# A change to a kernel

A Trainium2 kernel in Tile. Each change is traced through the code before it is run; then its result is given, and at the end why.

## The inputs

From the reference program:

~~~python
D_MODEL = 2048
BATCH = 1
SEQ = 256
DEPTH = 1
GRID_W = 64
GM_GROUPS = 8
GM_HEAD = 128
GM_WIDTH = GM_GROUPS * GM_HEAD
CHUNK = 128
NA_HEADS = 16
NA_HEAD_DIM = 64
NA_WIDTH = NA_HEADS * NA_HEAD_DIM
NA_KR = 8
NA_KC = 16
N_BRANCH = 2
IN_COLS = 2 * GM_WIDTH + 3 * NA_WIDTH + N_BRANCH * D_MODEL
D_FF = 5504
CONV_W = 3
RMS_EPS = 1e-6
LN_EPS = 1e-5
NEG_INF = -1e30
kernel_name = "hybrid_gmlp_natten_convffn_encoder"
_drawn_inputs = setup_inputs
def setup_inputs(seed: int = 0) -> dict:
    key = jax.random.key(seed)
    ks = jax.random.split(key, 17)
    f32 = jnp.float32
    n = lambda k, s: jax.random.normal(k, s, f32)
    return {
        "x": n(ks[0], (BATCH, SEQ, D_MODEL)),
        "norm_mix": 1.0 + 0.1 * n(ks[1], (DEPTH, D_MODEL)),
        "w_in": n(ks[2], (DEPTH, D_MODEL, IN_COLS)) * D_MODEL ** -0.5,
        "gm_ln_g": 1.0 + 0.1 * n(ks[3], (DEPTH, GM_WIDTH)),
        "gm_ln_b": 0.01 * n(ks[4], (DEPTH, GM_WIDTH)),
        "gm_w_s": n(ks[5], (DEPTH, GM_GROUPS, CHUNK, CHUNK)) * CHUNK ** -0.5,
        "gm_b_s": 1.0 + 0.1 * n(ks[6], (DEPTH, GM_GROUPS, CHUNK)),
        "na_rpb": 0.5 * n(ks[7], (DEPTH, NA_HEADS, 2 * NA_KR - 1, 2 * NA_KC - 1)),
        "w_branch": n(ks[8], (DEPTH, GM_WIDTH + NA_WIDTH, D_MODEL)) * GM_WIDTH ** -0.5,
        "w_out": n(ks[9], (DEPTH, D_MODEL, D_MODEL)) * D_MODEL ** -0.5,
        "norm_ffn": 1.0 + 0.1 * n(ks[10], (DEPTH, D_MODEL)),
        "w_up": n(ks[11], (DEPTH, D_MODEL, 2 * D_FF)) * D_MODEL ** -0.5,
        "conv_k": n(ks[12], (DEPTH, CONV_W, 2 * D_FF)) * CONV_W ** -0.5,
        "conv_b": 0.01 * n(ks[13], (DEPTH, 2 * D_FF)),
        "w_down": n(ks[14], (DEPTH, D_FF, D_MODEL)) * D_FF ** -0.5,
        "norm_final": 1.0 + 0.1 * n(ks[15], (D_MODEL,)),
    }
def setup_inputs(seed=0):
    import zlib
    import numpy as np
    out = dict(_drawn_inputs(seed))
    spreads = {}
    factors = {'gm_ln_b': 8.0, 'conv_b': 8.0}
    for name, (base, spread) in spreads.items():
        noise = np.random.default_rng([zlib.crc32(name.encode()), seed]).standard_normal(out[name].shape)
        drawn = base * np.exp(spread * noise) if base else spread * noise
        out[name] = __import__('jax').numpy.asarray(drawn.astype(out[name].dtype))
    for name, factor in factors.items():
        out[name] = (out[name] * factor).astype(out[name].dtype)
    return out
~~~

## The kernel

This version passes the check below. Parts that the changes do not touch are left out, as marked.

~~~python
from contextlib import ExitStack
import concourse.bass as bass
import concourse.tile as tile
from concourse import mybir
from concourse._compat import with_exitstack
from concourse.masks import make_identity
F32 = mybir.dt.float32
BF16 = mybir.dt.bfloat16
F32R = mybir.dt.float32r
AF = mybir.ActivationFunctionType
OP = mybir.AluOpType
AX = mybir.AxisListType
PSUM = bass.MemoryType.PSUM
T = 256
D = 2048
NT = T // 128
KD = D // 128
GMW = 1024
GMG = 8
HEADS = 16
NAW = 1024
DFF = 5504
NF = DFF // 128
IN_COLS = 2 * GMW + 3 * NAW + 2 * D
U0, V0, Q0, K0, VA0, GA0, GB0 = 0, 1024, 2048, 3072, 4096, 5120, 7168
RPB_R, RPB_C = 15, 31
NEG = -1e30
ROWS = T // 64
NBLK = 4
WIN = 32
WIN0 = (0, 8, 24, 32)
UNION = 40
HPG = 4
RUN = (ROWS - 1) * RPB_C + WIN
RMS_EPS = 1e-6
LN_EPS = 1e-5
LOAD_AHEAD = 5
SPLIT_AHEAD = 3
WAKE = 9
V_QUADS, V_ORDER = ((5,), (0, 1, 6, 7, 8, 9, 10, 11, 12, 13, 2, 3, 4, 5, 14, 15))
VA_QUADS, VA_ORDER = ((2, 4, 6), (6, 7, 0, 1, 2, 3, 10, 11, 4, 5, 14, 15, 12, 13, 8, 9))
X_TURN = ((0, 0), (3, 1), (4, 2), (5, 3), (1, 4), (2, 5), (6, 6), (7, 9))
SPLIT_TO = (2, 4, 4, 7, 8, 8, 11, 12, 12)
STATS_AT, NORM_AT, LN_AT, LATE_AT, ATTN_AT = ((7, 8, 10, 11, 13, 14, 15, 16), 17, 31, 33, 2)
LOAD_ROWS, LOAD_WS, LOAD_LN, LOAD_LATE = ((8, 11, 14, 17), 30, (24, 26, 28), 20)
GELU_AT = (21, 18)
X_SUMS = ((1, 5, 6), (2, 12, 13), (6, 18, 19))
# ... lines 48 to 59 stand in the diff
OUT_QUADS = ((1, 2, 3, 4, 5),) * 2
OUT_ORDER = ((10, 11, 0, 1, 6, 7, 2, 3, 8, 9, 4, 5, 12, 13, 14, 15),) * 2
OUT_SET = 3
OUT_JOB = (10, (15, 15, 15, 15), (17, 20))
OUT_SPLIT = ({3: (16, 14), 4: (5, 5)}, {3: (12, 10), 4: (12, 10)})
TURN_X2 = (13, 1)
Y_GAP = 224
PAD = 16
DOWN_PAIRS = (3, 5, 6, 7, 9, 10, 11, 13, 14, 15, 17, 18, 19)
DOWN_QUADS = (DOWN_PAIRS, (2, 4, 5, 6, 8, 9, 10, 12, 13, 14, 16, 17, 18))
DOWN_SPLIT = (6, 10, 14, 18)
DOWN_JOBS = ((1, 3), (5, 7), (9, 11), (13, 17))
FIN_AT = 36
@with_exitstack
def trunk_kernel(ctx, tc, x, x_t, vecs, w_in, ln_g, ln_b, w_st, b_s, rpb, w_branch, w_out, w_up, w_down,
                 norm_final, out):
    nc = tc.nc
    ctx.enter_context(tc.manual_schedule())
    def pool(name, side="left", bufs=1, space=None):
        kw = {} if space is None else {"space": space}
        st = ExitStack()
        p = st.enter_context(tc.tile_pool(name=name, bufs=bufs, side=side, reuse_waits="tile", **kw))
        return p, st
    def keep(name, side="left", bufs=1, space=None):
        p, st = pool(name, side, bufs, space)
        ctx.push(st)
        return p
    psum = keep("psum", bufs=8, space=PSUM)
    const = keep("const")
    wpool = keep("weights")
    tmp = keep("tmp")
    hpool = keep("hT")
    turns, turns_st = pool("turns")
    turns = {"p": turns}
    ypool, y_st = pool("yT", "right")
    junk = tmp.tile([128, 512], F32, name="junk")
    def bank():
        return psum.tile([128, 512], F32, name="bank")
    pieces = []
    def plan(src, row0, nk, blocks):
        first = len(pieces)
        for k in range(0, nk, 2):
            pieces.append((src, row0 + k * 128, min(2, nk - k), blocks, 128 * src.shape[-1]))
        return first
    def plan_wide(src, row0, order, c0):
        first = len(pieces)
        for k in order:
            pieces.append((src, row0 + k * 128, 2, (c0, 512, 1, 0), 512))
        return first
    raw, split_t = {}, {}
    whole, units, halved = {}, {}, set()
    n_loaded = [0]
    n_split = [0]
    def load_to(n):
        while n_loaded[0] < min(n, len(pieces)):
            i = n_loaded[0]
            n_loaded[0] += 1
            if i in preload:
                for f in preload[i]:
                    f()
            src, r0, kn, (c0, cn, nb, cs), step = pieces[i]
            if i in halved:
                kn = 1
            w = wpool.tile([128, 2, 512], F32, name="wraw", bufs=LOAD_AHEAD)
            ld = src.shape[-1]
            if i == 0:
                for k in range(kn):
                    nc.sync.dma_start(w[:, k, :cn], src[r0:r0 + 128, c0 + k * step:c0 + k * step + cn])
            elif nb == 1:
                nc.sync.dma_start(
                    w[:, :kn, :cn],
                    bass.AP(tensor=src.tensor, offset=src.offset + r0 * ld + c0,
                            ap=[[ld, 128], [step, kn], [1, cn]]))
            else:
                for b in range(nb):
                    nc.sync.dma_start(
                        w[:, :kn, b * cn:(b + 1) * cn],
                        bass.AP(tensor=src.tensor, offset=src.offset + r0 * ld + c0 + b * cs,
                                ap=[[ld, 128], [step, kn], [1, cn]]))
            raw[i] = w
            if i in whole:
                whole[i] = w
    def split_to(n):
        while n_split[0] < min(n, len(pieces)):
# ... lines 144 to 150 left out
            def part(k):
                nc.scalar.activation(h[:, k, :m], w[:, k, :m], AF.Copy)
                nc.vector.tensor_sub(l[:, k, :m], w[:, k, :m], h[:, k, :m].bitcast(F32))
            if i in units:
                part(slice(0, units[i]))
            elif i == 1:
                part(slice(0, 1))
                part(slice(1, 2))
            elif i:
                part(slice(0, kn))
            else:
                part(slice(0, 1))
                x_split(1)
                part(slice(1, 2))
# ... lines 165 to 167 left out
    def at(i, f):
        tasks.setdefault(i, []).append(f)
# ... lines 170 to 188 left out
    def spread_products(g, ps, i, h, l):
        kind, n0, nk, m, acts, done = g
        k0 = 2 * (i - n0)
        def high(k):
            for b, p in enumerate(ps):
                nc.tensor.matmul(p, h[:, k - k0, b * 128:(b + 1) * 128], acts(k), start=k == 0, stop=k == nk - 1)
        def low(k):
            for b, p in enumerate(ps):
# ... lines 197 to 208 left out
    def products(g, ps, i, b, h, l):
        kind, n0, nk, m, acts, done = g
        k0 = 2 * (i - n0)
        for kk in range(min(2, nk - k0)):
            k = k0 + kk
            a = acts(k)
            st, sp = k == 0, k == nk - 1
# ... lines 216 to 218 left out
            nc.tensor.matmul(p, xh, h[:, kk, :m], start=st, stop=False)
# ... lines 220 to 222 left out
    def run_group(g, by_block=0):
# ... lines 224 to 226 left out
        ps = None
        for i in range(n0, n1 - by_block):
            begin(i)
            h, l = split_t.pop(i)
            if ps is None:
                ps = [bank() for _ in range(nblk)]
# ... lines 233 to 246 left out
    def wide(src, row0, order, c0, acts, quads, room, done, sums=None, stored=None, split=None, late=False, lead=4, behind=()):
        n0 = plan_wide(src, row0, order, c0)
        boxes = {}
        for q in quads:
# ... lines 251 to 266 left out
            halves = late and q == quads[0]
            at(i - 3, lambda i=i, b=b, halves=halves: weight_sums(i, b, room, halves))
            if halves:
                at(i - 2, lambda b=b: b.pop("rest")())
            at(i - (1 if q in behind else 2), lambda b=b: weight_sums_split(b, room))
        return ("wide", n0, order, acts, quads, boxes, done)
    def sum_acts_at(i, j, box, pair, room, name, early=False):
        at(i, lambda: act_sums(pair(), box, room, early))
        at(j, lambda: act_sums_split(box, room, name))
    def triple(p, x, h, l, st, sp, **kw):
        xh, xl = x
        nc.tensor.matmul(p, xh, h, start=st, stop=False, **kw)
        nc.tensor.matmul(p, xl, h, start=False, stop=False, **kw)
        nc.tensor.matmul(p, xh, l, start=False, stop=sp, **kw)
    def act_blocks(w, a11, a21, a12, a22):
        s3, n1, p2, s4 = (w[:, n * 128:(n + 1) * 128] for n in range(4))
        nc.vector.tensor_sub(s3, a11, a21)
        nc.vector.tensor_sub(n1, a22, a21)
        nc.vector.tensor_add(p2, n1, a11)
        nc.vector.tensor_sub(s4, a12, p2)
    def act_sums(a, box, room, early):
        w = room("f", F32)
        f = w[:, 0].rearrange("p (k t) -> p k t", k=2)
        if early:
            for kk in range(2):
                nc.scalar.activation(f[:, kk], xr[:, 2 * a + kk], AF.Copy, scale=gmix[:, 2 * a + kk:2 * a + kk + 1])
        else:
            nc.vector.tensor_add(f, a[:, :, 0, :].bitcast(F32), a[:, :, 1, :].bitcast(F32))
        act_blocks(w[:, 1], *(f[:, k, t * 128:(t + 1) * 128] for k in range(2) for t in range(2)))
        box["w"] = w
    def turned_sums(q, box):
        f, w = mg["f", q], out_sums_room("f", F32)
        act_blocks(w[:, 1], *(f[:, n * 128:(n + 1) * 128] for n in range(4)))
        box["w"] = w
    def act_sums_split(box, room, name):
        w = box.pop("w")
        o = room(name, F32R)
        nc.scalar.activation(o[:, 0], w[:, 1], AF.Copy)
        nc.vector.tensor_sub(o[:, 1], w[:, 1], o[:, 0].bitcast(F32))
        box["s"], box["tile"] = sums_of(o), o
    def sums_of(o):
        return [(o[:, 0, n * 128:(n + 1) * 128], o[:, 1, n * 128:(n + 1) * 128]) for n in range(4)]
    def weight_sums(i, box, room, halves=False):
        r0, r1 = whole.pop(i), whole.pop(i + 1)
        t13, t24 = room("t13", F32), room("t24", F32)
        box["w"] = (t13, t24)
        def rest():
            nc.vector.tensor_add(t24[:, 1], t13[:, 0], r1[:, 1])
            nc.vector.tensor_add(t24[:, 0], r1[:, 0], t24[:, 1])
        nc.vector.tensor_add(t13[:, 0], r0[:, 0], r0[:, 1])
        nc.vector.tensor_add(t13[:, 1], r0[:, 1], r1[:, 1])
        if halves:
            box["rest"] = rest
        else:
            rest()
    def weight_sums_split(box, room):
        u = []
        for name, t in zip(("13", "24"), box.pop("w")):
            h, l = room("h" + name, F32R), room("l" + name, F32R)
            nc.scalar.activation(h, t, AF.Copy)
            nc.vector.tensor_sub(l, t, h.bitcast(F32))
            u.append((h, l))
        split_sums(box, u)
    def split_sums(box, u):
        box["t"] = {1: [x[:, 0] for x in u[0]], 3: [x[:, 1] for x in u[0]],
                    2: [x[:, 1] for x in u[1]], 4: [x[:, 0] for x in u[1]]}
    def run_wide(g, tail=0):
        kind, n0, order, acts, quads, boxes, done = g
        n1 = n0 + len(order)
        P = C = None
        begun = set()
        def first(t, c):
            new = (t, c) not in begun
            begun.add((t, c))
            return new
        def x_of(k, t):
            a = acts(k)
            return a[:, 0, t * 128:(t + 1) * 128], a[:, 1, t * 128:(t + 1) * 128]
        def plain(i, t, c):
            h, l = split_t[i]
            added = tail and (t, c) == (NT - 1, 1)
            kw = {"skip_group_check": True} if added else {}
            triple(C[t][c], x_of(order[i - n0], t), h[:, c], l[:, c], first(t, c), i == n1 - 1, **kw)
# ... lines 350 to 356 stand in the diff
                for t, c in ((0, 0), (0, 1), (1, 0), (1, 1)) if i > 1 else ((0, 0), (1, 0), (0, 1), (1, 1)):
                    plain(i, t, c)
                split_t.pop(i)
                continue
# ... lines 361 to 367 stand in the diff
                triple(C[0][0], x_of(k1, 0), h1[:, 0], l1[:, 0], first(0, 0), False)
                triple(C[0][1], boxes[q]["acts"]["s"][3], h1[:, 1], l1[:, 1], first(0, 1), False)
                split_t.pop(i)
                split_t.pop(i + 1)
                continue
            S, W = boxes[q]["acts"]["s"], boxes[q]["t"]
            triple(P[1], S[1], *W[1], st, sp)
            triple(P[3], S[0], *W[3], st, sp)
            triple(P[2], S[2], *W[2], st, sp)
            triple(C[1][0], x_of(k1, 1), *W[4], first(1, 0), False)
            if sp:
                done[0](P, i)
        if not tail:
            done[1](C, n1)
            return
        for t in range(NT):
            for c in range(2):
                for i in range(n1 - tail, n1):
                    if t == 0 and c == 0:
                        begin(i)
                    plain(i, t, c)
                done[1](C, t, c)
    def finish_tasks():
        i = cur[0] + 1
        while any(tasks.values()):
            run_tasks(i)
            i += 1
    idle = hpool.tile([128, 2 * 2 * T * 2], BF16, name="h7")
    nc.vector.memset(idle[:, :512], 1.0)
    ident = const.tile([128, 128], F32)
    make_identity(nc, ident)
    xin, xin_st = pool("xin")
    xs = xin.tile([128, NT, D], F32)
    xall = xin.tile([128, KD + KD * T], F32, name="xr")
    gmix, xr = xall[:, :KD], xall[:, KD:].rearrange("p (k t) -> p k t", t=T)
    def load_x(c0, n):
        nc.sync.dma_start(xs[:, :, c0:c0 + n],
                          bass.AP(tensor=x.tensor, offset=x.offset + c0, ap=[[D, 128], [128 * D, NT], [1, n]]))
    def load_xt(k, n, queue=None):
        c = slice(KD + k * T if k else 0, KD + (k + n) * T)
        (queue or nc.sync).dma_start(xall[:, c], x_t[:, c])
    const.tile([128, PAD], F32, name="pad")
    gffn = const.tile([128, KD], F32)
    ck = const.tile([128, 4, 2 * NF], F32)
    load_xt(0, 1, nc.scalar)
    load_xt(1, 1, nc.scalar)
    def load_late():
        nc.sync.dma_start(gffn, vecs[:, :KD])
        nc.sync.dma_start(ck.rearrange("p a b -> p (a b)"), vecs[:, KD:])
    def load_ws():
        nc.sync.dma_start(gm_pool["wsT"], w_st)
    one = const.tile([128, 1], F32)
    nc.vector.memset(one, 1.0)
    def sqrt_ready():
        nc.scalar.activation(one, one, AF.Sqrt)
    sqrt_ready()
    wake = bank()
    def keep_awake(n):
        for _ in range(n):
            nc.tensor.matmul(wake, idle[:, :128], idle[:, :512], start=True, stop=True)
    keep_awake(WAKE)
    def root(name, ssum, n, eps):
        a, r, s = (const.tile([128, ssum.shape[-1]], F32, name=f"{name}_{c}") for c in "ars")
        nc.vector.tensor_scalar(a, ssum, 1.0 / n, float(eps), op0=OP.mult, op1=OP.add)
        nc.scalar.activation(s, a, AF.Sqrt)
        return a, r, s
    def rstd(name, ssum, n, eps):
        return inverse(*root(name, ssum, n, eps))
    def inverse(a, r, s):
        nc.vector.reciprocal(r, s)
        nc.vector.tensor_mul(s, r, r)
        nc.vector.tensor_mul(s, s, a)
        nc.vector.tensor_scalar(s, s, -0.5, 1.5, op0=OP.mult, op1=OP.add)
        nc.vector.tensor_mul(r, r, s)
        return r
    def bcast_cols(r):
        rb = const.tile([128, T], F32, name="rb")
        p = bank()
        for t in range(NT):
            nc.tensor.matmul(p[:, t * 128:(t + 1) * 128], r[:, t:t + 1].to_broadcast([128, 128]), ident,
                             start=True, stop=True)
        nc.scalar.activation(rb, p[:, :T], AF.Copy)
        return rb
    def split_pair(p, dsts, gs):
        for kk in range(2):
            nc.scalar.activation(dsts[kk][:, 0, :], p[:, kk * T:(kk + 1) * T], AF.Copy,
                                 scale=1.0 if gs is None else gs[:, kk:kk + 1])
        for kk in range(2):
            hi, lo, v = dsts[kk][:, 0, :].bitcast(F32), dsts[kk][:, 1, :], p[:, kk * T:(kk + 1) * T]
            if gs is None:
# ... lines 458 to 460 left out
    def split_plain(p, dst):
        nc.scalar.activation(dst[:, 0, :], p, AF.Copy)
# ... lines 463 to 471 left out
    def x_split(k):
        a, g = xT[k], gmix[:, k:k + 1]
        if k:
            nc.scalar.activation(a[:, 0, :], xr[:, k], AF.Copy, scale=g)
# ... lines 476 to 485 left out
    def open_y():
        late = [n for *_, w, o in GATE_SUMS for n in (w, o)]
# ... lines 488 to 494 left out
        at(Y_LATE, rest)
# ... lines 496 to 498 left out
    def post_sums(P, x, spare):
        p1, p5, p6, p7 = P
        (x11, x12), (x21, x22) = x
        nc.scalar.activation(x11, p1, AF.Copy)
# ... lines 503 to 510 left out
    def ev_v_sums(P, i):
        def go():
            v = gm_pool["v"] = [gm_pool["p"].tile([128, GMW], F32, name=f"vg{t}") for t in range(NT)]
            gm_pool["v4"] = [[v[t][:, c * 512:(c + 1) * 512] for c in range(2)] for t in range(NT)]
            post_sums(P, gm_pool["v4"], junk)
        at(i + 1, go)
    def ev_v(ps, i):
        add_sums(ps, gm_pool["v4"])
        su = gm_pool["sum"] = const.tile([128, NT], F32, name="vsum")
# ... lines 520 to 525 left out
    def ln_stats():
        i = cur[0]
        nm = const.tile([128, NT], F32, name="nmu")
        s2 = const.tile([128, NT], F32, name="vs2")
        s4 = const.tile([128, NT, 2], F32, name="vs4")
        nr = const.tile([128, NT], F32, name="nmr")
# ... lines 532 to 570 left out
    def combine(ps):
        outs = []
        bs = []
        for p in ps:
            t = turns["p"].tile([128, T], F32, name="tb", bufs=3)
            nc.scalar.activation(t, p[:, T:], AF.Copy)
# ... lines 577 to 582 left out
    def mix(g):
        end_mix()
        p = bank()
# ... lines 586 to 596 left out
    def ev_va_sums(P, i):
        def go():
            va = at_pool["va"] = [first_room(n, F32) for n in ("t13", "t24")]
            at_pool["va4"] = [[v[:, c] for c in range(2)] for v in va]
            post_sums(P, at_pool["va4"], junk)
        at(i + 1, go)
    def ev_va(ps, i):
        add_sums(ps, at_pool["va4"])
        va = at_pool["va"]
        def scale():
            for t in range(NT):
                nc.scalar.activation(va[t], va[t], AF.Copy, scale=st1["r"][:, t:t + 1])
# ... lines 609 to 621 left out
    def ev_qk(j):
        def done(ps, i):
            a = combine(ps)
            rows_of = (slice(0, 64), slice(64, 128))
            def spread(b):
# ... lines 627 to 632 left out
                for s in range(2):
# ... lines 634 to 636 left out
                    nc.scalar.activation(packed(qs[own]), in_blocks(q[own]), AF.Copy)
                    nc.scalar.activation(ks[own], k[own], AF.Copy)
                    nc.scalar.activation(ks[oth], k[own], AF.Copy)
# ... lines 640 to 648 left out
    def bias_start(i, g):
        A = at_pool["p"]
        runs = []
        def load(b, r):
            t, half = divmod(b, 2)
            if b % 2 == 0 and r == 0:
                runs.append(A.tile([128, HPG, 128], F32, name=f"run{t}"))
            nc.gpsimd.dma_start(
                runs[t][half * 64 + r:half * 64 + 64:ROWS, :, :RUN],
# ... lines 658 to 660 left out
        def keep_window(b):
            t, half = divmod(b, 2)
            own = slice(half * 64, (half + 1) * 64)
# ... lines 664 to 669 left out
            def select(dst, src, n, side):
                sign, base, k0, k1 = side
                nc.gpsimd.affine_select(out=dst[:, :, k0:k1], in_=src[:, :, k0:k1] if src is dst else src,
# ... lines 673 to 690 left out
    def attend(hp, i):
        A = at_pool["p"]
        box = {}
        def scores():
            Q, K, KL = at_pool.pop(("qk", hp))
            pp = [bank() for _ in range(2)]
            for s in range(2):
                for t in range(NT):
                    o = pp[s][:, t * ROWS * UNION:(t + 1) * ROWS * UNION].rearrange("p (r c) -> p r c", r=ROWS)
                    c, k0 = slice(t * 128, (t + 1) * 128), WIN0[2 * t]
                    for n, k in enumerate((K[s], KL[s])):
# ... lines 702 to 705 left out
            for s in range(2):
                for half in range(2):
                    own = slice(half * 64, (half + 1) * 64)
                    v = pp[s][own, :NT * ROWS * UNION].rearrange("p (t r c) -> p t r c", t=NT, c=UNION)
                    nc.vector.scalar_tensor_tensor(
                        sc[own, s].rearrange("p t (r c) -> p t r c", c=WIN), v[:, :, :, half * 8:half * 8 + WIN], 0.125,
                        bias[own, :, (2 * hp + s) % HPG].rearrange("p t (r c) -> p t r c", c=WIN),
                        op0=OP.mult, op1=OP.add)
            mx = const.tile([128, 2, NT], F32, name="mx", bufs=2)
            sm = const.tile([128, 2, NT], F32, name="sm", bufs=2)
            nc.vector.tensor_reduce(mx, sc, axis=AX.X, op=OP.max, negate=True)
            box.update(p=sc, mx=mx, sm=sm)
            if hp % 2 and hp < HEADS // 2 - 1:
                bias_start(cur[0] + 1, hp // 2 + 1)
        def soft():
            sc, mx, sm = box["p"], box["mx"], box["sm"]
            for s in range(2):
                for t in range(NT):
                    nc.scalar.activation(sc[:, s, t, :], sc[:, s, t, :], AF.Exp, bias=mx[:, s, t:t + 1],
                                         accum_out=sm[:, s, t:t + 1])
            nc.vector.reciprocal(sm, sm)
        def weigh():
            sc, sm = box["p"], box["sm"]
            for s in range(2):
                for t in range(NT):
                    nc.scalar.activation(sc[:, s, t, :], sc[:, s, t, :], AF.Copy, scale=sm[:, s, t:t + 1])
        def turn():
            sc = box["p"]
            pT = A.tile([128, 2, NT, 128], F32, name="pT", bufs=1)
            pp = bank()
            for s in range(2):
                for t in range(NT):
                    c = (s * NT + t) * 128
                    nc.tensor.transpose(pp[:, c:c + 128], sc[:, s, t, :], ident)
            nc.scalar.activation(pT.rearrange("p a b c -> p (a b c)"), pp, AF.Copy)
            box["pT"] = pT
        def apply():
            pT = box["pT"]
            pp = bank()
            for b in range(NBLK):
                for s in range(2):
                    h, q = 2 * hp + s, (b % 2) * 64
                    nc.tensor.matmul(pp[s * 64:(s + 1) * 64, b * 64:(b + 1) * 64],
                                     at_pool["v"][:, b, h * 64:(h + 1) * 64], pT[:, s, b // 2, q:q + 64],
                                     start=True, stop=True, skip_group_check=True)
            at_pool["done"] = at_pool.get("done", 0) + 1
            y = yT[GMG + hp]
            nc.scalar.activation(in_blocks(y[:, 0, :]), packed(pp[:, :T]), AF.Copy)
            nc.vector.tensor_sub(in_blocks(y[:, 1, :]), packed(pp[:, :T]), in_blocks(y[:, 0, :]).bitcast(F32))
        at(i, scores)
        at(i + 1, soft)
        at(i + 3, weigh)
        at(i + 5, turn)
        at(i + 8, apply)
    mg = {}
    def gate_tile(br):
        mg["t", br] = mg["p"].tile([128, NT, 1024], F32, name=f"g{br}")
    def ev_gate(br, j):
        def done(ps, i):
            if j == 0:
                gate_tile(br)
            g = mg[br, j] = mg["t", br][:, :, j * 512:(j + 1) * 512]
            for t in range(NT):
                nc.scalar.activation(g[:, t, :], ps[t], AF.Sigmoid, scale=st1["r"][:, t:t + 1])
        return done
    def ev_gate_sums(br):
        def done(P, i):
            def go():
                gate_tile(br)
                mg["x", br] = [[mg["t", br][:, t, c * 512:(c + 1) * 512] for c in range(2)] for t in range(NT)]
                post_sums(P, mg["x", br], junk)
            at(i + 1, go)
        return done
    def ev_gate_wide(br):
        def done(ps, i):
            g = mg["t", br]
            add_sums(ps, mg["x", br])
            def sigmoid():
                for t in range(NT):
                    nc.scalar.activation(g[:, t, :], g[:, t, :], AF.Sigmoid, scale=st1["r"][:, t:t + 1])
            at(i + 1, sigmoid)
            for c in range(2):
                mg[br, 2 + c] = g[:, :, c * 512:(c + 1) * 512]
        return done
    def ev_branch(br, j):
        def done(ps, i):
            g = mg[br, j]
            for t in range(NT):
                nc.vector.tensor_mul(g[:, t, :], ps[t], g[:, t, :])
# ... lines 795 to 801 stand in the diff
        for c in range(half * 4, half * 4 + 4):
            mg["mT"] += new_pair(p, f"m{c}")
            mg["pairs"].append(pair_of[p, f"m{c}"])
    mg["mT"], mg["pairs"] = [], []
    def turn_m(j):
        g = mg[1, j]
        for k2 in range(2):
            p = bank()
            for kk in range(2):
                c = k2 * 2 + kk
                for t in range(NT):
                    nc.tensor.transpose(p[:, kk * T + t * 128:kk * T + (t + 1) * 128],
                                        g[:, t, c * 128:(c + 1) * 128], ident)
            k = j * 4 + k2 * 2
            if k // 2 in OUT_PAIRS:
                f = mg["f", k // 2] = mg["fp"].tile([128, 512], F32, name=f"f{k // 2}")
                nc.scalar.activation(f, p, AF.Copy)
            split_pair(p, mg["mT"][k:k + 2], None)
    rs = {}
    def ev_sums(j, room):
        def done(P, i):
            x2 = rs["x2"]
            p1, p5, p6, p7 = P
            x11, x12, x21, x22 = (x2[:, t, c * 512:(c + 1) * 512] for t in range(2) for c in (j, j + 1))
            m = {}
            def first_half():
                ab, cd = room("t13", F32), room("t24", F32)
                m["v"], m["u3"], m["w"] = cd[:, 0], cd[:, 1], ab[:, 0]
                nc.scalar.activation(ab[:, 0], p1, AF.Copy)
                nc.vector.tensor_add(x11, p1, x11)
                nc.vector.tensor_sub(ab[:, 1], ab[:, 0], p6)
                nc.vector.tensor_add(m["v"], p5, ab[:, 1])
                nc.vector.tensor_add(m["u3"], p7, ab[:, 1])
                nc.vector.tensor_add(m["w"], p5, m["u3"])
            def second_half():
                nc.vector.tensor_sub(x12, x12, m["v"])
                nc.vector.tensor_add(x21, x21, m["u3"])
                nc.vector.tensor_sub(x22, x22, m["w"])
            at(i + 1, first_half)
            at(i + 2, second_half)
        return done
    def load_residual(j):
        nc.gpsimd.dma_start(rs["x2"][:, :, j * 512:(j + 1) * 512],
                            bass.AP(tensor=x.tensor, offset=x.offset + j * 512,
                                    ap=[[D, 128], [128 * D, NT], [1, 512]]))
    def ev_out(g):
        def done(ps, i):
            x2 = rs["x2"]
            for t in range(NT):
                for c in range(2):
                    v = x2[:, t, (2 * g + c) * 512:(2 * g + c + 1) * 512]
                    nc.vector.tensor_add(v, ps[t][c], v)
            def squares(j):
                for t in range(NT):
                    nc.scalar.activation(junk, x2[:, t, j * 512:(j + 1) * 512], AF.Square,
                                         accum_out=rs["ss"][:, t, j:j + 1])
            for c in range(2):
                at(i + TURN_X2[g] + c, lambda j=2 * g + c: turn_x2(j))
                at(i + 3 + c, lambda j=2 * g + c: squares(j))
            if g == 1:
                at(i + 5, norm2)
        return done
    def norm2():
        s = const.tile([128, NT], F32, name="ss2")
        nc.vector.tensor_reduce(s, rs["ss"], axis=AX.X, op=OP.add)
        r = rstd("n2", s, D, RMS_EPS)
        at(cur[0] + 3, lambda: rs.__setitem__("rb", bcast_cols(r)))
    def turn_x2(j):
        x2 = rs["x2"]
        for k2 in range(2):
            p = bank()
            for kk in range(2):
                c = j * 4 + k2 * 2 + kk
                for t in range(NT):
                    nc.tensor.transpose(p[:, kk * T + t * 128:kk * T + (t + 1) * 128],
                                        x2[:, t, c * 128:(c + 1) * 128], ident)
            k = j * 4 + k2 * 2
            rs["h", k], rs["h", k + 1] = new_pair(hpool, f"h{k // 2}")
            split_pair(p, (rs["h", k], rs["h", k + 1]), gffn[:, k:k + 2])
    ff = {}
    def ev_up(f0, nb):
        def done(ps, i):
            n = nb
            a = []
            own = {}
            for p in ps:
                t = turns["p"].tile([128, T], F32, name="tb", bufs=3)
                nc.scalar.activation(t, p[:, T:], AF.Copy)
                u = turns["p"].tile([128, T], F32, name="ta", bufs=6)
                nc.vector.tensor_add(u, p[:, :T], t)
                a.append(u)
            def conv(b):
                c = []
                for u, ch in ((a[b], f0 + b), (a[n + b], NF + f0 + b)):
                    nc.vector.tensor_mul(u, u, rs["rb"])
                    v = ff["p"].tile([128, T], F32, name="tc", bufs=4)
                    nc.scalar.activation(v, u, AF.Identity, scale=ck[:, 1, ch:ch + 1], bias=ck[:, 3, ch:ch + 1])
                    c.append((u, v, ch))
                for u, v, ch in c:
                    nc.vector.scalar_tensor_tensor(v[:, 1:], u[:, :T - 1], ck[:, 0, ch:ch + 1], v[:, 1:],
                                                   op0=OP.mult, op1=OP.add)
                    nc.vector.scalar_tensor_tensor(v[:, :T - 1], u[:, 1:], ck[:, 2, ch:ch + 1], v[:, :T - 1],
                                                   op0=OP.mult, op1=OP.add)
                at(cur[0] + 1, lambda: gate(b, c[0][1], c[1][1]))
            def gate(b, g, v):
                nc.scalar.activation(g, g, AF.Silu)
                nc.vector.tensor_mul(g, g, v)
                at(cur[0] + 1, lambda: split_plain(g, ff["a"][f0 + b]))
                own[b] = g
                if b and f0 // 2 in ff["kept"]:
                    at(cur[0] + 2, sums)
                    at(cur[0] + 3, sums_split)
            def sums():
                own["w"] = ff["more"].tile([128, 512], F32, name="sw")
                act_blocks(own["w"], *(own[k][:, t * 128:(t + 1) * 128] for k in range(2) for t in range(2)))
            def sums_split():
                o = ff["more"].tile([128, 2, 512], F32R, name="so")
                split_plain(own["w"], o)
                nc.gpsimd.dma_start(ff["kept"][f0 // 2], o.bitcast(F32))
            at(i + 1, lambda: conv(0))
            if n > 1:
                at(i + (5 if f0 + 3 == NF else 3), lambda: conv(1))
        return done
    fin = {}
    def add_down(p, t, j):
        x2 = rs["x2"]
        c = slice(j * 512, (j + 1) * 512)
        nc.vector.tensor_add(x2[:, t, c], p, x2[:, t, c])
    def columns_of(t, j):
        return rs["x2"][:, t, j * 512:(j + 1) * 512]
    def square_columns(t, j, v=None):
        nc.scalar.activation(junk, columns_of(t, j) if v is None else v, AF.Square, accum_out=fin["ss"][:, t, j:j + 1])
    def scale_columns(t, j):
        c = rs["x2"][:, t, j * 512:(j + 1) * 512]
        nc.vector.tensor_mul(c, c, fin["g", j])
    def ev_down(ps, i):
        for j in range(2):
            for t in range(NT):
                add_down(ps[t][j], t, j)
        def squares(j):
            for t in range(NT):
                square_columns(t, j)
        def columns(j):
            for t in range(NT):
                scale_columns(t, j)
            at(cur[0] + 3, fin["load"])
        for j in range(2):
            at(i + 2 + j, lambda j=j: squares(j))
            at(i + 4 + j, lambda j=j: columns(j))
    def finish_start():
        fin["part"] = const.tile([128, NT], F32, name="part")
        nc.vector.tensor_reduce(fin["part"], fin["ss"][:, :, 0:2], axis=AX.X, op=OP.add)
        nc.vector.tensor_scalar(fin["part"], fin["part"], 1.0 / D, RMS_EPS, op0=OP.mult, op1=OP.add)
    def finish(ps, t, c):
        x2 = rs["x2"]
        last = t == NT - 1 and c == 1
        if c == 0:
            fin["y", t] = hpool.tile([128, 2, 512], F32, name=f"h{t}")
        y, g = fin["y", t], fin["g", 2 + c]
        if last:
            square_columns(t, 2 + c, ps[t][c])
        else:
            add_down(ps[t][c], t, 2 + c)
            square_columns(t, 2 + c)
            nc.vector.tensor_mul(y[:, c], columns_of(t, 2 + c), g)
        if c == 0:
            if t:
                fin["out"]()
            else:
                p = ps[NT - 1][1]
# ... lines 972 to 978 stand in the diff
        a, r, q, e, both = (const.tile([128, 1], F32, name=f"{n}3{t}") for n in "arqeb")
        nc.scalar.activation(q, ss, AF.Sqrt, scale=1.0 / D, bias=pt)
        nc.vector.tensor_scalar(a, ss, -0.5 / D, fin["half", t], op0=OP.mult, op1=OP.add)
        nc.vector.reciprocal(r, q)
        nc.vector.scalar_tensor_tensor(e, r, r, a, op0=OP.mult, op1=OP.mult)
        nc.vector.tensor_scalar(both, e, 1.5, r, op0=OP.add, op1=OP.mult)
        v = x2[:, t]
        def put(c0, c1, queue=nc.sync):
            queue.dma_start(out[0, t * 128:(t + 1) * 128, c0:c1], v[:, c0:c1])
        def scale(c0, c1, u=None):
            w = v[:, c0:c1]
            nc.vector.tensor_scalar(w, w if u is None else u, both, None, op0=OP.mult)
        def write():
            scale(0, 1024)
            scale(1536, D, y[:, 1])
            nc.scalar.activation(v[:, 1024:1536], y[:, 0], AF.Copy, scale=both)
            put(0, 1024)
            put(1536, D)
            put(1024, 1536)
        def write_last():
            nc.scalar.activation(v[:, 1024:1536], y[:, 0], AF.Copy, scale=both)
            nc.scalar.activation(v[:, 768:1024], v[:, 768:1024], AF.Copy, scale=both)
            scale(0, 768)
            put(0, 768)
            nc.vector.scalar_tensor_tensor(v[:, 1536:], ps[t][c], both, g, op0=OP.mult, op1=OP.mult)
            put(1536, D)
            put(768, 1536, nc.scalar)
        if last:
            write_last()
        else:
            fin["out"] = write
    w_in2 = w_in[0]
    w_br, w_o, w_u, w_d = w_branch[0], w_out[0], w_up[0], w_down[0]
    xt = lambda k: xT[k]
    s_room = {}
    def sums_room(name, dt):
        return s_room["p"].tile([128, 2, 512], dt, name=name)
    xsq = const.tile([128, NT, 4], F32)
    def x_root():
        s = const.tile([128, NT], F32, name="ss1")
        nc.vector.tensor_reduce(s, xsq, axis=AX.X, op=OP.add)
        st1["root"] = root("n1", s, D, RMS_EPS)
    def x_norm():
        st1["r"] = inverse(*st1["root"])
    at(NORM_AT, x_root)
    first_sums = {2 * q: {} for q, _, _ in X_SUMS}
    g_v = wide(w_in2, 0, V_ORDER, V0, xt, V_QUADS, first_room, (ev_v_sums, ev_v), first_sums)
    g_va = wide(w_in2, 0, VA_ORDER, VA0, xt, VA_QUADS, first_room, (ev_va_sums, ev_va), first_sums)
    for n, (q, i, j) in enumerate(X_SUMS):
        sum_acts_at(i, j, first_sums[2 * q], lambda q=q: q,
                    lambda name, dt, i=i: first_room("s2" if name == "f" and i < 16 else name, dt), f"s{n}", True)
    g_u = [stationary(w_in2, 0, KD, U0 + j * 512, 512, 1, 0, xt, ev_u(j)) for j in range(2)]
    def g_qk(j):
        return stationary(w_in2, 0, KD, Q0 + j * 256, 256, 2, K0 - Q0, xt, ev_qk(j))
    def g_gate(br, j):
        return natural(w_in2, 0, KD, (GA0, GB0)[br] + j * 512, 512, xt, ev_gate(br, j))
    def g_branch(br, j):
        return natural(w_br, br * 1024, 8, j * 512, 512, lambda k: yT[br * 8 + k], ev_branch(br, j))
    g_at = [g_qk(0), g_gate(0, 0), g_qk(1), g_gate(1, 0), g_qk(2), g_gate(0, 1), g_qk(3), g_gate(1, 1),
            g_branch(0, 0), g_branch(0, 1)]
    g_m = [g_branch(1, 0), g_branch(1, 1)]
    m_sums = {2 * q: {} for q in OUT_PAIRS}
    g_kept, x_kept = {}, {}
    gate_turn, gate_held = [0], {}
    def split_read(kept, g, tile_of, queue=nc.gpsimd):
        def read(pair, box, n):
            u = box.setdefault("u", [])
            u.append([tile_of(pair, p + n) for p in "hl"])
            for t, src in zip(u[-1], kept[pair, g][n]):
                queue.dma_start(t.bitcast(F32), src)
            if len(u) == 2:
                split_sums(box, u)
        return read
    def kept_sums(pair, box):
        held = [s for p, s in gate_held.values() if p == pair]
        if held:
            box["s"] = held[0]
            return
        n = GATE_TILES[gate_turn[0]]
        gate_turn[0] += 1
# ... lines 1059 to 1062 left out
    g_gw = [wide(w_in2, 0, GATE_ORDER[br], (GA0, GB0)[br] + 1024, xt, GATE_QUADS[br], sums_room,
                 (ev_gate_sums(br), ev_gate_wide(br)), stored=kept_sums, lead=2, behind=((), (0,))[br],
                 split=(GATE_SPLIT[br], split_read(g_kept, br, lambda pair, name: sums_room("k" + name, F32R), nc.sync)))
            for br in range(2)]
    g_m2 = [g_branch(br, j) for j in (2, 3) for br in range(2)]
    out_room = {n: f"h{m}" for m, n in enumerate(("s0", "s1", "s2", "s3", "h13", "l13", "h24", "l24"))}
# ... lines 1069 to 1072 left out
    def split_ahead(src, kept, room, high, queue, pair, g, c0, load_at, adds, splits, later, raw=None, last=False):
# ... lines 1074 to 1082 left out
        def split(c):
            w = box["w"][:, c:c + 2]
            h = box[c] = room().tile([128, 2, 512], F32R, name=high(c))
            nc.scalar.activation(h, w, AF.Copy)
# ... lines 1087 to 1099 left out
    def split_rows(name, pair, g):
        return {m: [dram.tile([128, 2, 512], F32, name=f"{name}_{h}{m}_{pair}_{g}") for h in "hl"]
# ... lines 1102 to 1107 left out
    g_o = [wide(w_o, 0, OUT_ORDER[g], g * 1024, lambda k: mg["mT"][k], OUT_QUADS[g], sums_room,
                (ev_sums(2 * g, sums_room), ev_out(g)), m_sums, split=(OUT_SPLIT[g], split_read(t_kept, g, out_split_tile)), late=g == 0) for g in range(2)]
    dram = keep("dram", space=bass.MemoryType.DRAM)
    for n, (pair, g) in enumerate((pair, g) for g in range(2) for pair in OUT_SPLIT[g]):
# ... lines 1112 to 1115 left out
    for n, (pair, br) in enumerate((pair, br) for br in range(2) for pair in GATE_SPLIT[br]):
# ... lines 1117 to 1123 left out
    for n, q in enumerate(GATE_KEPT):
        at(KEEP_AT[n], lambda q=q: keep_sums(q))
    for q in GATE_KEPT + GATE_MADE:
        x_kept[q] = dram.tile([128, 2, 512], F32, name=f"xsums{q}")
    def sums_job(q, i, j, tiles):
# ... lines 1129 to 1135 left out
        def split():
            w, o = box["w"], box["o"]
            nc.scalar.activation(o[:, 0], w[:, 1], AF.Copy)
# ... lines 1139 to 1149 left out
    sums_job(GATE_MADE[-1], g_at[8][1] + GATE_LATE, g_at[8][1] + GATE_LATE + 1, in_jobs)
    for n, q in enumerate(OUT_PAIRS):
        i = g_m2[0][1] + OUT_SUMS[n]
        at(i, lambda n=n, q=q: turned_sums(q, m_sums[2 * q]))
# ... lines 1154 to 1158 left out
    h_room = {n: f"h{i}" for i, n in enumerate(("t13", "t24", "h13", "h24", "l13", "l24", "s0", "s1"))}
# ... lines 1160 to 1186 left out
    for n, (c, _) in enumerate(X_TURN[2:]):
        preload.setdefault(n + 4, []).append(lambda c=c: load_xt(2 * c, 2))
    for n, i in enumerate(LOAD_ROWS):
# ... lines 1190 to 1196 left out
        at(i, lambda c=c: x_chunk(c))
    def x_stats(c, t):
        nc.scalar.activation(junk, xs[:, t, c * 512:(c + 1) * 512], AF.Square, accum_out=xsq[:, t, c:c + 1])
    for n, i in enumerate(STATS_AT):
        at(i, lambda n=n: x_stats(*divmod(n, 2)))
# ... lines 1202 to 1210 left out
    for n, (dst, src) in enumerate(((gm_pool["g"], ln_g), (gm_pool["b"], ln_b),
# ... lines 1212 to 1215 left out
    def open_attn():
        xin_st.close()
        A, at_pool["st"] = pool("attn")
# ... lines 1219 to 1233 left out
    mg["p"], mg_st = pool("merge", "right")
    mg["fp"], f_st = pool("turned", "right")
# ... lines 1236 to 1241 left out
    at_pool["st"].close()
# ... lines 1243 to 1247 left out
    for g in g_gw:
# ... lines 1249 to 1251 left out
    s_room["p"], s_room["st"] = pool("sums")
    for g in g_m2:
        run_group(g)
    rs["ss"] = const.tile([128, NT, 4], F32, name="ss_2")
# ... lines 1256 to 1269 left out
    s_room["st"].close()
    for half in (1, 0):
        mg["m_st", half].close()
# ... lines 1273 to 1279 left out
    def open_conv():
        ff["p"], fc["st"] = pool("conv", "right")
# ... lines 1282 to 1290 left out
    def open_fin():
        fc["st"].close()
        fin["p"], fin_st = pool("fin", "right")
        ctx.push(fin_st)
        for _ in range(2):
            load_fin()
    fin["ss"] = const.tile([128, NT, 4], F32, name="ss_3")
    at(g_dn[0][1] + FIN_AT, open_fin)
    def load_fin():
        j = fin["next"] = fin.get("next", -1) + 1
        fin["g", j] = fin["p"].tile([128, 512], F32, name="gfin", bufs=2)
        nc.gpsimd.dma_start(fin["g", j], bass.AP(tensor=norm_final.tensor, offset=norm_final.offset + j * 512,
                                                 ap=[[0, 128], [1, 512]]))
    fin["load"] = load_fin
# ... lines 1305 to 1312 left out
def kernel(**inputs):
# ... lines 1314 to 1331 left out
    for i, (shape, dtype) in enumerate(_OUTS):
# ... lines 1333 to 1339 left out
~~~

## The check

Each version is built for the chip and then run in the instruction-level simulator with its race detector on. The run must end, and the outputs must be finite and agree with the reference within bounds. A version can fail by a data race, a semaphore race, a deadlock, NaN or inf, wrong values, a read of memory that it has not written, or a refusal by the build. The simulator fills memory that was never written with NaN and refuses most reads of bytes that still belong to an earlier tile. Tile gives a tile its slot at its first write; tiles of one tag take their slots in the order in which the code first writes them, while other ready work may be reordered; a deadlock over slots is found when the kernel is built.

## Change 1, to the kernel above

~~~diff
--- before.py
+++ after.py
@@ -48,12 +48,12 @@
 GATE_KEPT, GATE_MADE = (1, 2, 6), (0, 3, 4)
 GATE_QUADS = ((0, 1, 2, 4, 5, 6),) * 2
 GATE_ORDER = ((2, 3, 0, 1, 4, 5, 10, 11, 12, 13, 6, 7, 8, 9, 14, 15), (8, 9, 6, 7, 12, 13, 14, 15, 2, 3, 0, 1, 4, 5, 10, 11))
-GATE_SPLIT = ({0: (2, 4, 3), 3: (2, 3, 2)}, {3: (2, 3, 3), 0: (2, 1, 1)})
+GATE_SPLIT = ({0: (2, 4, 3), 3: (2, 3, 2)}, {3: (2, 2, 2), 0: (2, 1, 1)})
 GATE_TILES = (0, 1, 2, 0, 1, 2, 2, 1, 0)
 GATE_FIRST = (40, (44, 46, 48, 48), (49, 51))
 GATE_JOB = (3, (6, 6, 7, 7), (9, 12))
 GATE_SUMS = ((0, 38, 40, "y4", "y5"), (3, 39, 40, "y6", "y7"))
-GATE_LATE, Y_LATE = 7, 44
+GATE_LATE, Y_LATE, TURN_LATE = 7, 44, 2
 KEEP_AT = (22, 25, 29)
 OUT_PAIRS = (0, 1, 2, 3, 4)
 OUT_SUMS = (1, 3, 6, 9, 13)
@@ -350,7 +350,10 @@
         for i in range(n0, n1 - tail):
             begin(i)
             q, r = divmod(i - n0, 2)
-            if C is None:
+            if C is None and q in quads:
+                c = [bank() for _ in range(8)]
+                P, C = [c[0], c[3], c[5], c[4]], [c[1:3], c[6:]]
+            elif C is None:
                 c = [bank() for _ in range(4)]
                 C = [c[:2], c[2:]]
             if q not in quads:
@@ -361,7 +364,7 @@
             st, sp = q == quads[0], q == quads[-1]
             k, k1 = order[2 * q:2 * q + 2]
             if r == 0:
-                if st:
+                if P is None:
                     P = [bank() for _ in range(4)]
                 (h0, l0), (h1, l1) = split_t[i], split_t[i + 1]
                 triple(P[0], x_of(k, 0), h0[:, 0], l0[:, 0], st, sp)
@@ -795,7 +798,7 @@
             if br == 1:
                 for t in range(NT):
                     nc.vector.tensor_add(g[:, t, :], g[:, t, :], mg[0, j][:, t, :])
-                at(i + 1 if j == 3 else g_gw[1][1] - 1 if j == 1 else i + 2, lambda: turn_m(j))
+                at(i + 1 if j == 3 else g_m2[0][1] + TURN_LATE if j == 1 else i + 2, lambda: turn_m(j))
         return done
     def open_m(half):
         p, mg["m_st", half] = pool(f"mT{half}")
@@ -972,7 +975,7 @@
                 nc.vector.tensor_add(p, p, columns_of(NT - 1, 3))
             pt = fin["pt", t] = const.tile([128, 1], F32, name=f"p3{t}")
             nc.vector.tensor_scalar(pt, fin["ss"][:, t, 2:3], 1.0 / D, fin["part"][:, t:t + 1], op0=OP.mult, op1=OP.add)
-            half = fin["half", t] = const.tile([128, 1], F32, name=f"h3{t}")
+            half = fin["half", t] = fin["part"][:, t:t + 1]
             nc.vector.tensor_scalar(half, pt, -0.5, None, op0=OP.mult)
             return
         pt, ss = fin["pt", t], fin["ss"][:, t, 3:4]
~~~

### Trace

1. The diff, hunk by hunk.
   - `GATE_SPLIT`: pair 3 of the second wide gate group goes from `(2, 3, 3)` to `(2, 2, 2)`. The numbers feed a DRAM read through `split_read` into "k..." tiles of the sums room.
   - `TURN_LATE = 2` is a new constant.
   - `run_wide` start: when the first quad is in `quads`, eight PSUM banks are created at once and shared between `P` and `C`.
   - `run_wide`, r == 0: `if st` becomes `if P is None`.
   - `ev_branch`: `turn_m(1)` moves from `g_gw[1][1] - 1` to `g_m2[0][1] + TURN_LATE`.
   - `finish`: `half` stops being its own `h3{t}` tile and becomes column t of `fin["part"]`.

2. `GATE_SPLIT`. The printed consumer is `split_read`, whose `read` issues two dma_starts on `nc.sync` per call and sets `box["t"]` after the second. Which element of the tuple is the lead of each read is in lines 252 to 266, left out. Both values only move by one piece. Tile makes the semaphores for those tiles, so a shifted read should not become a race. Whether it now meets its slot in time cannot be settled from the printed lines.

3. Bank order. Is the new list in the order of first writes? For a gate group q = 0 is in quads.
   - At r = 0 the writes are `P[0]`, then `C[0][0]`, then `C[0][1]`.
   - At r = 1 they are `P[1]`, `P[3]`, `P[2]`, `C[1][0]`.
   - `C[1][1]` comes first in `plain` at q = 3.

   The map gives P[0]=c0, C[0][0]=c1, C[0][1]=c2, P[1]=c3, P[3]=c4, P[2]=c5, C[1][0]=c6, C[1][1]=c7. It matches exactly. `c[1:3]` and `c[6:]` are lists of two. Eight distinct banks fit bufs=8, as the former four plus four did.

4. `if P is None`. For `V_QUADS = (5,)` or `OUT_QUADS` starting at 1, q = 0 is not in quads, so C takes four banks and P stays None until q equals quads[0]. Four banks are then made once. In a gate group P is set already, and `st` is still computed for the start flag of the triples. At q = 1 P is not None and accumulation goes on. The start flags are unchanged, and each group has a bank to itself, so the zero region of the Trainium skill's "PSUM — Partial Sum Buffer" page is not shared.

5. `half`. For t = 0: `pt` is written from `fin["part"][:, 0:1]`, then `half` overwrites that column with -0.5 * pt. Does anything read part column 0 afterwards? The only printed reader is the pt line of that t. For t = 1 column 1 is still intact, since t = 0 touched column 0 alone. The later `tensor_scalar(a, ss, -0.5 / D, fin["half", t], ...)` reads a [128, 1] fp32 operand in SBUF, which is legal. Tile tracks the read of `part` and the write that follows. The values are equal to before.

6. `turn_m(1)`: where are the two indices? Pieces are numbered as groups are built: `g_at`, `g_m`, `g_gw[0]`, `g_gw[1]`, then `g_m2`. Let G be `g_gw[1][1]`. A wide group has 16 pieces, so `g_gw[1]` covers G to G+15 and `g_m2[0][1]` is G+16. The old task ran at G-1; the new one runs at G+18. Task registration happens in `g_m[1]`'s done, before both, and `g_m2` is bound by then. A natural group takes NT = 2 banks, and `turn_m` needs two more, so PSUM is not short at G+18.

7. Does the consumer of its outputs still follow? `turn_m(1)` makes `mT` entries 4 to 7 and `f2`, `f3`. `turned_sums(2)` is at G+16+6 and `turned_sums(3)` at G+16+9. Both are after G+18. That side holds.

8. Do its inputs survive until G+18? `turn_m(1)` takes `g = mg[1, 1]`. That key was set in `ev_gate(1, 1)` as `mg["t", 1][:, :, 512:1024]`, a view of the tile named "g1" made by `gate_tile(1)` at j == 0. The pool is `pool("merge", "right")`, bufs=1, and the tile call gives no bufs of its own. The tag "g1" thus has one slot.

9. Who makes the next "g1"? `ev_gate_sums(1)`: its `go` calls `gate_tile(1)` again, then `post_sums(P, mg["x", 1], junk)`, whose first line writes x11 of the new tile. `done[0]` is called at sp, which is q = 6, r = 1, so i = G+13, and `go` runs at G+14. The key `mg[1, 1]` keeps pointing at the old tile, because `ev_gate_wide` sets only `mg[br, 2 + c]`.

10. Compare the orders. Before: the transposes of the old g1 at G-1, the first write of the new g1 at G+14. After: the first write of the new g1 at G+14, the transposes of the old g1 at G+18. The new tile needs the only "g1" slot, and the slot's release depends on every accessor of the old tile, `nc.tensor.transpose(..., g[:, t, c * 128:...], ident)` at G+18 among them.

11. Can the scheduler run those transposes first? `tc.manual_schedule()` is in force, so the written order stands on each engine. The ScalarE copy `nc.scalar.activation(x11, p1, AF.Copy)` would wait for TensorE transposes at G+18. On TensorE these come after the matmuls of `g_m2[0]`, which need banks. The bank order itself closes the circle: those banks reuse slots of P of `g_gw[1]`, released only when `post_sums` has read them. P[0] cannot be released until the very copy that waits. The cycle is closed.

12. Could the merge pool be reopened between the groups, so that the new g1 is elsewhere? It is opened once in the printed lines, and `gate_tile` uses `mg["p"]` both times. Lines 1236 to 1251 are partly left out; however, `ev_branch(br, 2)` goes on using `mg[br, 2]` there, and no hunk adds a pool or a second buffer.

13. Weighing. The bank renumbering, the `P is None` test and the reuse of `part` hold up; the `GATE_SPLIT` shift is unresolved but small. The moved `turn_m(1)` reads a tile four pieces after its single slot is due to its successor. The successor's first write waits on a release that depends on later instructions, which themselves depend on banks that are released only after that write. This is certain on every schedule and should be found as a slot deadlock when the kernel is built. The less likely form is a refused read of the old tile's bytes, should the slot be handed over regardless. The forecast is a deadlock.

Verdict before the run: it deadlocks (chance of passing: 4 in 100).

### Result

The version deadlocked.

~~~text
DeadlockException: Deadlock detected!
Tile g1_4983 (needed by I-4984, InstActivation from kernel.py::505) is waiting for a slot of tag 'g1' (without tag= or offset=, a tile's tag is its name) of pool 'merge' (bufs=1); all of that tag's slots are held by g1_2688.
Tile bank_5040 (needed by I-5042, InstMatmult from kernel.py::219) is waiting for a slot of tag 'bank' (without tag= or offset=, a tile's tag is its name) of pool 'psum' (bufs=8); all of that tag's slots are held by bank_4683, bank_4684, bank_4685, bank_4686, bank_4687, bank_4688, bank_4689, bank_4690.
Tile wraw_5122 (needed by I-5123, InstDMACopy from kernel.py::129) is waiting for a slot of tag 'wraw' (without tag= or offset=, a tile's tag is its name) of pool 'weights' (bufs=5); all of that tag's slots are held by wraw_4977, wraw_5001, wraw_5034, wraw_5054, wraw_5079.
If the tiles on a line above must be live at the same time, raise bufs= for their tag or give some of them another tag.
  line 1338, in kernel: with _tile.TileContext(nc) as tc:
~~~

## Trying a fix

Steps 8 to 11 found it: `g1_4983` is the second `gate_tile(1)`, first written by `post_sums`; `g1_2688` is the tile that the moved `turn_m(1)` still reads. The banks and `wraw` tiles queue behind. One cure is that the turn precedes that write; within the group, its eight banks leave none for it.

~~~diff
--- before.py
+++ after.py
@@ -54,5 +54,5 @@
 GATE_JOB = (3, (6, 6, 7, 7), (9, 12))
 GATE_SUMS = ((0, 38, 40, "y4", "y5"), (3, 39, 40, "y6", "y7"))
-GATE_LATE, Y_LATE, TURN_LATE = 7, 44, 2
+GATE_LATE, Y_LATE, TURN_LATE = 7, 44, 1
 KEEP_AT = (22, 25, 29)
 OUT_PAIRS = (0, 1, 2, 3, 4)
@@ -799,5 +799,5 @@
                 for t in range(NT):
                     nc.vector.tensor_add(g[:, t, :], g[:, t, :], mg[0, j][:, t, :])
-                at(i + 1 if j == 3 else g_m2[0][1] + TURN_LATE if j == 1 else i + 2, lambda: turn_m(j))
+                at(i + 1 if j == 3 else g_gw[1][1] - TURN_LATE if j == 1 else i + 2, lambda: turn_m(j))
         return done
     def open_m(half):
~~~

`turn_m(1)` runs again at G-1, as in the passing version, so the old `g1` is released before G+14 and its two banks come before the group's eight. No tile or space is added. The bank order and the reuse of `part` stay and look sound. The remaining risk is the shifted `GATE_SPLIT` read, whose handling is in left-out lines and which this deadlock may have hidden. Chance of passing: 90 in 100.

The patched version passed the check.

The run confirms that with the turn back at G-1 the build ends and the check passes; the patched version was not run on a chip. The patch cures the fault, but it gives up the later turn: with `TURN_LATE` at 1 the task stands where the passing kernel had it. The `GATE_SPLIT`, bank and `half` hunks stay and passed together; none was tested alone. The sentence before the patch that the group's eight banks leave none for the turn is too broad. A bank is taken at its first write, and `C[1][1]` is first written at G+6, so until then the group itself holds at most seven. The run therefore does not show that no place within the group would do.

## Why change 1 failed

The rule that decides the case is this: a tile takes its slot at its first write, not at the `tile` call, and with bufs=1 that write waits for the last access of the tile before it. The pool "merge" gives "g1" one slot. Before the change the transposes of `turn_m(1)` at G-1 were written ahead of the first write at G+14, so the wait ran backwards in the written order and always ended. After it, the transposes at G+18 are written behind the first matmuls of `g_m2[0]`. The message shows their bank, `bank_5040`, waiting while all eight banks are held, and the `P` banks among those are free only after the `post_sums` whose first write waits for the transposes.

On a chip. The build stops while the instructions are being ordered, so no program exists and nothing reaches a chip.

The trace in hindsight. Steps 8 to 10 decided it and hold: one slot for "g1", new first write at G+14, old reads at G+18. Recounted, a wide group has 16 pieces, quad 6 ends at G+13, and the reads come 18 - 14 = 4 pieces after the write.

Step 11's claim that the written order stands on each engine under `tc.manual_schedule()` rests on a printed line, and the outcome agrees. Step 13's "certain on every schedule" rests on the same ground; the build shows the deadlock for the order that it made. Step 2 left the `GATE_SPLIT` shift open because it rests on left-out lines. The patched version keeps that hunk with the bank and `half` hunks, so the result settles those doubts for the check, for the hunks taken together.

To carry over. When a task that reads a tile is moved later, find the first write that needs its slot: with bufs=1, that of the next tile under the same tag. Count both piece indices. If the read is written after that write, it must not have to wait for the write through data, a slot or an engine's queue. If the task also needs banks, check that it does not fall where a group holds all of them.
